# A change to a kernel

A Trainium2 kernel in raw Bass. Each change is traced through the code before it is run; then its result is given, and at the end why.

## The inputs

From the reference program:

~~~python
D_MODEL = 2048
BATCH = 1
SEQ = 256
DEPTH = 1
N_MEM = 256
NORM_EPS = 1e-6
SSD_WIDTH = D_MODEL // 2
SSD_HEAD_DIM = 64
SSD_HEADS = SSD_WIDTH // SSD_HEAD_DIM
SSD_GROUPS = 2
SSD_HEADS_PER_GROUP = SSD_HEADS // SSD_GROUPS
SSD_STATE = 128
SSD_CONV = 4
SSD_CHUNK = 128
SSD_CONV_DIM = SSD_WIDTH + 2 * SSD_GROUPS * SSD_STATE
SSD_IN = SSD_WIDTH + SSD_CONV_DIM + SSD_HEADS
RWKV_WIDTH = D_MODEL - SSD_WIDTH
RWKV_HEAD_DIM = 64
RWKV_HEADS = RWKV_WIDTH // RWKV_HEAD_DIM
RWKV_DECAY_RANK = 96
RWKV_AAA_RANK = 96
RWKV_GATE_RANK = 256
RWKV_IN = 3 * RWKV_WIDTH + RWKV_DECAY_RANK + RWKV_AAA_RANK + RWKV_GATE_RANK
RWKV_LN_EPS = 64e-5
MIX_WIDTH = SSD_WIDTH + RWKV_WIDTH
D_IN = SSD_IN + RWKV_IN
XATTN_HEADS = 4
XATTN_HEAD_DIM = D_MODEL // XATTN_HEADS
D_FF = 4 * D_MODEL
GRID_W = 64
CTX_LEN = 256
D_MIX = D_MODEL
HEAD_DIM = 128
NA_WIDTH = D_MIX // 2
NA_HEADS = NA_WIDTH // HEAD_DIM
NA_KH = 8
NA_KW = 16
FN_WIDTH = D_MIX // 4
FN_GROUPS = 4
HY_ORDER = 2
HY_BANDS = 16
def setup_inputs(seed=0):
    out = dict(first_inputs(seed))
    for name, value in second_inputs(seed + 1).items():
        if name != "x":
            out[name + "_2"] = value
    return out
def setup_inputs(seed=0):
    import zlib
    import numpy as np
    out = dict(_drawn_inputs(seed))
    spreads = {}
    factors = {'norm_mix_g': 2.709,
     'ssd_conv_b': 6.753,
     'ssd_norm_g': 4.999,
     'rwkv_w2': 7.308,
     'rwkv_a0': 4.184,
     'rwkv_k_k': 4.581,
     'rwkv_k_a': 3.123,
     'rwkv_ln_w': 8.0,
     'rwkv_ln_b': 8.0,
     'norm_x_g': 8.0,
     'norm_mem_g': 8.0,
     'norm_ffn_g': 3.398,
     'final_norm_g': 2.852,
     'norm1_g_2': 8.0,
     'norm2_g_2': 21.844,
     'na_rpb_2': 64.0,
     'hy_conv_b_2': 40.078,
     'hy_b1_2': 7.274,
     'hy_b2_2': 8.0,
     'hy_freq_2': 8.0,
     'hy_bias_2': 8.0,
     'mix_norm_g_2': 35.392,
     'ffn_conv_b_2': 24.304,
     'final_norm_g_2': 20.679}
    for name, (base, spread) in spreads.items():
        noise = np.random.default_rng([zlib.crc32(name.encode()), seed]).standard_normal(out[name].shape)
        drawn = base * np.exp(spread * noise) if base else spread * noise
        out[name] = jnp.asarray(drawn.astype(out[name].dtype))
    for name, factor in factors.items():
        out[name] = (out[name] * factor).astype(out[name].dtype)
    return out
~~~

## The kernel

This version passes the check below. Parts that the changes do not touch are left out, as marked.

~~~python
from contextlib import ExitStack
from itertools import accumulate, islice
import concourse.bass as bass
from concourse import mybir
F32 = mybir.dt.float32
F32R = mybir.dt.float32r
ACT = mybir.ActivationFunctionType
ALU = mybir.AluOpType
AX_X = mybir.AxisListType.X
ADD, SUB, MUL, MAX, MIN = ALU.add, ALU.subtract, ALU.mult, ALU.max, ALU.min
P = 128
T = 256
# ... lines 13 to 15 left out
NA0 = 8
WK = 2
# ... lines 18 to 29 stand in the diff
COLS = [("norm_mix_g", 16), ("conv_w", 48), ("conv_b", 12), ("ssd_g", 8), ("ssd_d", 8), ("dt_bias", 1),
        ("a_log", 1), ("mu", 28), ("w0", 8), ("a0", 8), ("k_k", 8), ("k_a", 8), ("r_k", 8), ("ln_w", 8),
# ... lines 32 to 38 left out
    out, at = {}, 0
# ... lines 40 to 46 left out
    def up(self, *points):
        self.n += self.by
        for point in points:
            self.points[point] = self.n
        return self.sem, self.by
    def at(self, *point):
        return self.sem, self.points.get(point[0] if len(point) == 1 else point, self.by)
# ... lines 54 to 78 left out
        self.parts, self.seen, self.due = list(parts), set(), 0.0
# ... lines 80 to 90 left out
    def beside(self, product, every=1.0):
        for weight in product:
            self.due = min(self.due, 0.0) + every * (1.0 if weight is None else weight)
            while self.due > 0 and self.parts:
                self.due -= self.step()
# ... lines 96 to 98 left out
    def rest(self):
        while self.parts:
            self.step()
def alternate(*parts):
    live = list(parts)
    while live:
        for part in list(live):
            got = next(part, "over")
            if got == "over":
                live.remove(part)
            yield None if got == "over" else got
def idle(n, weight=None):
    for _ in range(n):
        yield weight
def then(what, e):
    what(e)
    yield
def part(steps, n):
    for _ in range(n):
        yield next(steps)
def weave(main, extra, per):
    n = 0
    for weight in main:
        yield weight
        n += 1
        if n % per == 0:
            for other in islice(extra, 2):
                yield other
# ... lines 127 to 135 left out
def build(nc, A_, out):
    top = ExitStack()
    with top:
        counts = []
        def count(name, by=1):
            counts.append(Count(top.enter_context(nc.semaphore("s_" + name)), by))
# ... lines 142 to 144 left out
        def scope(side="left"):
            st = ExitStack()
            return st, lambda name, shape, dt=F32: st.enter_context(nc.sbuf_tensor(name, shape, dt, side=side))
        base, new = scope()
        PSUM = top.enter_context(nc.psum_tensor("psum", [P, 8, 512], F32))
# ... lines 150 to 154 left out
        MT = new("mats", [P, len(MATS) * P])
        MOD = new("mod", [P, 96, 2])
# ... lines 157 to 159 left out
        ident, ones, bones = (MT[:, i * P:(i + 1) * P] for i in range(3))
        s1, new = scope()
        HX = new("h1", [P, 16, 2 * T], F32R)
        HH, HL = HX[:, :, 0:T], HX[:, :, T:2 * T]
        sm, new = scope()
# ... lines 165 to 172 left out
        sb, new = scope()
# ... lines 174 to 177 left out
        sx, new = scope()
# ... lines 179 to 181 left out
        sp, new = scope()
        HF = new("hf", [P, 2, 2048])
# ... lines 184 to 192 left out
        rk, new = scope("right")
        RK = new("rk", [P, 28, T + 1])
        sc, new = scope()
# ... lines 196 to 211 left out
        sx, new = scope()
# ... lines 213 to 215 left out
        sx, new = scope()
# ... lines 217 to 234 left out
        xt, new = scope("right")
        XT = new("xt", [P, 16, T])
        r0, new = scope("right")
        GX = new("g", [P, 16, 2 * T], F32R)
        GH, GL = GX[:, :, 0:T], GX[:, :, T:2 * T]
        s4, new = scope()
        TM = new("tm4", [P, 8, T])
        ACC = new("acc4", [P, T])
        AC2 = new("acc4b", [P, T])
# ... lines 244 to 247 left out
        s5, new = scope()
# ... lines 249 to 253 left out
        r1, new = scope("right")
        CH = new("chi", [P, 16, T], F32R)
        CL = new("clo", [P, 16, T], F32R)
# ... lines 257 to 275 stand in the diff
        MS = new("ms", [P, 2, T])
# ... lines 277 to 300 stand in the diff
        SQA = new("sqa", [P, 2, T])
        RSA = new("rsa", [P, 2, T])
# ... lines 303 to 309 stand in the diff
        KXD = nc.dram_tensor("kx_scratch", (P, 16, T), F32).ap()
        VXD = nc.dram_tensor("vx_scratch", (P, 2, 2048), F32).ap()
        SPD = nc.dram_tensor("spec_scratch", (P, 4096), F32).ap()
        def col(name, j=0, rows=P):
            return PK[0:rows, off[name] + j:off[name] + j + 1]
# ... lines 315 to 317 left out
        hi, lo, mm = count("hi"), count("lo"), count("mm")
        ev_a, ev_v = count("evac_act"), count("evac_dve")
        ada = Stage(count, "ada")
        fn, spt, ssd, mem, rw, mx = (Stage(count, n) for n in ("fnorm", "spec", "ssd", "mem", "rwkv", "mix"))
        res, xat, ctx, ff1, sn = (Stage(count, n) for n in ("res", "xattn", "ctx", "ffn1", "norm2"))
        inn, nat, hyn, fou, mgd, ff2 = (Stage(count, n) for n in ("inner", "na", "hyena", "fourier", "merged", "ffn2"))
# ... lines 324 to 334 left out
        def plan(name, w, k0, kt, spans, by, together=1):
            PL[name] = []
            for group in [spans[:together]] + [[span] for span in spans[together:]]:
                ck = min(CS // group[0][1], 4)
                ids = [[] for _ in group]
                for (c0, n), mine in zip(group, ids):
                    PL[name].append((len(blocks_made), c0, n, mine))
                    blocks_made.append(by)
                for k in range(0, kt, ck):
                    m = min(ck, kt - k)
                    for (c0, n), mine in zip(group, ids):
                        mine.append(chunk(w, k0, k, m, c0, n))
                        yield
# ... lines 348 to 350 left out
        def cols(a, b, step=CN):
            return [(c, min(step, b - c)) for c in range(a, b, step)]
        def plan_ada(name, a, b):
            PL[name] = []
            for n in range(a, b):
                PL[name].append((n, []))
                for k in range(0, 16, 2):
                    PL[name][-1][1].append(chunk("ada_w_2", 0, k, 2, 512 * n, 512))
                    plain.add(len(chunks) - 1)
                    yield
        def made(steps):
            for _ in steps:
                pass
        PL = {}
        made(plan("in_ssd", "w_in", 0, 16, cols(0, 2560) + [(2560, 128)], "v"))
        made(plan("in_rwkv", "w_in", 0, 16, cols(2576, 5648, 256) + [(5648, 224), (5840, 256)], "v"))
        woven = plan_ada("ada1", 0, NA0)
# ... lines 368 to 370 left out
        made(plan("out", "w_out", 0, 16, cols(0, 2048, 256), "v", 2))
        made(plan("xq", "xattn_wq", 0, 16, cols(0, 2048, 256), "v"))
# ... lines 373 to 388 stand in the diff
            made(plan(f"dd{i}", "ffn_w_down_2", 11 * i, 11, cols(0, 2048, 256), "v"))
# ... lines 390 to 405 left out
        def product_done(e, name):
            e.wait_ge(*mm.at("chunk", final(name)))
        def tile_of(g, q):
            return PSUM[:, 2 * (g % 2) + q // 2, (q % 2) * T:(q % 2) * T + T]
# ... lines 410 to 416 left out
        def last_ends(e, name):
            for g, _, _, _ in PL[name][-2:]:
                e.wait_ge(*(ev_a if blocks_made[g] == "a" else ev_v).at("blk", g))
# ... lines 420 to 433 left out
        def stream(e, split, ahead, blocks, evac=None, post=None, carry=None, per=1, last=None):
# ... lines 435 to 452 left out
        def gemm_p(e, blocks, pairs, need, starts=None, carry=None):
# ... lines 454 to 482 left out
        def gemm_wide_p(e, blocks, X, need, carry=None):
# ... lines 484 to 536 left out
        def tok_tile(g, r, n):
            return PSUM[:, 2 * (g % 2) + r * n // 512, r * n % 512:r * n % 512 + n]
        def tok_stream(e, split, ahead, blocks, nr, evac=None, last=None):
            for bi, (g, c0, n, ids) in enumerate(blocks):
                for ci, (i, k0, m) in enumerate(ids):
                    split(e, reach(i, ahead))
                    if last and bi == len(blocks) - 1:
                        last(e, ci)
                    yield
                if evac:
                    for r in range(nr):
                        evac(e, g, r, bi, n, "blk" if r == nr - 1 else "part")
        def ada_first_g(e):
            e.memset(SF[:, 16:31, :], 0.0).then_inc(*ada.g.up("sf"))
        def ada_first_a(e):
# ... lines 552 to 556 left out
            e.activation(sf[:, 1, 0:16], cols_of("c_ctx", 0, 16), ACT.Silu).then_inc(*ada.a.up("sf"))
        def ada_first_v(e):
# ... lines 559 to 565 stand in the diff
                for j in range(4):
                    x = e.matmul(PSUM[:, ada_bank(n), 2 * j:2 * j + 2], mo[:, 128 * j:128 * j + 128], CB[:, :], start=True, stop=True)
                x.then_inc(*ada.p.up(("mod", n)))
# ... lines 569 to 589 left out
        def ada_a(e, name, mo, hi_to, weight=None):
# ... lines 591 to 602 left out
        def ada_v(e, name, lo_to, weight=None):
            def modulation(n):
                e.wait_ge(*ada.p.at("mod", n))
                e.tensor_tensor(MOD[:, 4 * n:4 * n + 4, :], PSUM[:, ada_bank(n), 0:8].rearrange("p (n c) -> p n c", c=2),
                                bc(cols_of("ada_b", 4 * n, 4), 2, [P, 4, 2]), ADD).then_inc(*ada.v.up(("mod", n)))
            for n, ids in PL[name]:
                for ci, (i, k0, m) in enumerate(ids):
                    lo_to(e, reach(i, 2))
                    if ci == 6 and n > PL[name][0][0]:
                        modulation(n - 1)
                    yield weight
            modulation(PL[name][-1][0])
# ... lines 615 to 1274 left out
            e.tensor_tensor(RT[:, :, :], RT[:, :, :], rr, MUL).then_inc(*rw.v.up(("rt", hf)))
# ... lines 1276 to 1656 left out
            e.tensor_tensor(HL[:, 4 * g:4 * g + 4, :], mixed_of(g), HH[:, 4 * g:4 * g + 4, :].bitcast(F32), SUB).then_inc(*mx.v.up(("lo", g)))
        def add_v(e, name, g, q, t, what, scale=None):
            e.wait_ge(*mm.at("tile", g, q))
            for n, half in enumerate((second_of(g, q), first_of(g, q))):
                if n:
                    e.wait_ge(*ev_v.now())
                if scale is None:
                    x = e.tensor_tensor(XT[:, t, :], half, XT[:, t, :], ADD)
# ... lines 1665 to 1670 stand in the diff
                e.wait_ge(*res.g.at(key, name, t - 2))
            e.activation(acc if t == 0 else sq[:, t % 2, :], XT[:, t, :], ACT.Square,
                         scale=1.0 if gain is None else gain(t)).then_inc(*res.a.up((key, name, t)))
# ... lines 1674 to 1688 left out
        def factor_p(e, name, acc, bank=4, key="acc"):
            e.wait_ge(*res.g.at(key, name, 15))
            e.matmul(PSUM[:, bank, 0:T], ones, acc, start=True, stop=True).then_inc(*res.p.up(("ss", key, name)))
# ... lines 1692 to 1787 left out
            e.scalar_tensor_tensor(r, r, 0.0, RS[:, 0, :], MAX, MUL).then_inc(*ev_v.up(("up", i, t)))
# ... lines 1789 to 1807 left out
            e.tensor_tensor(HL[:, t, :], RB[:, t % 4, :], HH[:, t, :].bitcast(F32), SUB).then_inc(*ff1.v.up(("lo", i, t)))
# ... lines 1809 to 1817 left out
        def ctx_gains_v(e):
            mod_gain(e, 0, "norm1_g", 16, 1).then_inc(*ctx.v.up())
            mod_gain(e, 1, "norm1_g", 16, 0).then_inc(*ctx.v.up())
# ... lines 1821 to 1839 stand in the diff
            e.activation(xb, xa, ACT.Sqrt, bias=col("eps6"), scale=1.0 / 2048).then_inc(*inn.a.up("xb"))
            yield
            yield from normed_a(e, inn, TM, GH, lambda j: GS[:, 1, j:j + 1], lambda j: MOD[:, j, 0:1])
            for _ in range(4):
# ... lines 1844 to 1849 stand in the diff
            e.tensor_tensor(xa, rx, rx, MUL).then_inc(*inn.v.up())
            e.wait_ge(*inn.v.now())
            e.wait_ge(*res.p.at("ss", "acc2", "dn3"))
# ... lines 1853 to 1861 left out
            for j in range(16):
                x = e.scalar_tensor_tensor(XT[:, j, :], XT[:, j, :], col("final_g", j), rx, MUL, MUL)
# ... lines 1864 to 1882 stand in the diff
        def fh_evac_a(e, g, q, t, what):
            e.wait_ge(*mm.at("tile", g, q))
            if t == 4:
                e.wait_ge(*fills.at("hpad"))
# ... lines 1887 to 1893 stand in the diff
            e.dma_start(BI[:, h % 2, :, :], A_["bias"][h].rearrange("(a p) t -> p a t", p=P)).then_inc(*d_bi[h % 2].up(("head", h)))
# ... lines 1895 to 1897 left out
            e.tensor_tensor(BI[:, h % 2, :, :], BI[:, h % 2, :, :], MS[:, :, :], ADD).then_inc(*nat.g.up(("bias", h)))
            for _ in range(8):
                yield
        def na_p(e, h):
            yield
# ... lines 1903 to 1910 stand in the diff
                e.matmul(PSUM[:, 4, :], QT2[:, h, 128 * qt:128 * qt + 128], K2[:, h, :], start=True, stop=True).then_inc(*nat.p.up(("qk", u)))
# ... lines 1912 to 1973 left out
        def fourier_p(e):
            for g in range(4):
# ... lines 1976 to 1982 stand in the diff
                    x = e.matmul(PSUM[:, 1 + 2 * (g % 2), T * tq:T * tq + T], FT[:, g, 128 * tq:128 * tq + 128], FC[:, 1024:1280],
                                 start=True, stop=True)
                x.then_inc(*fou.p.up(("ab", g)))
# ... lines 1986 to 1997 left out
        def fourier_a(e):
            for g in range(4):
                e.wait_ge(*fou.p.at("ab", g))
                e.activation(AB[:, :, g, :], PSUM[:, 1 + 2 * (g % 2), :].rearrange("p (q t) -> p q t", q=2), ACT.Copy).then_inc(*fou.a.up(("ab", g)))
                yield
            for g in range(4):
# ... lines 2004 to 2010 stand in the diff
                elif k == 8:
                    e.wait_ge(*fou.a.at("y", 3))
# ... lines 2013 to 2016 left out
                e.activation(TMX[:, :, :], Y2[:, k:k + 4, :], ACT.Square).then_inc(*mgd.a.up(("sq", k)))
                yield
# ... lines 2019 to 2047 stand in the diff
            e.reciprocal(RG[:, :], RG[:, :]).then_inc(*mgd.v.up())
            e.wait_ge(*mgd.v.now())
            for k in range(a_, b_, 4):
# ... lines 2051 to 2068 stand in the diff
                for i in (1, 0):
# ... lines 2070 to 2075 stand in the diff
                kr, ki = SPEC[:, 0, :, :], SPEC[:, 1, :, :]
# ... lines 2077 to 2080 left out
                e.tensor_tensor(YF[:, 1, :, :], z, ki, MUL).then_inc(*hyn.v.up(("yf", o)))
# ... lines 2082 to 2084 left out
                e.tensor_tensor(Q1[:, :, :], z, ki, MUL).then_inc(*hyn.v.up(("q1", o)))
                e.tensor_tensor(Q3[:, :, :], z, kr, MUL).then_inc(*hyn.v.up(("q3", o)))
# ... lines 2087 to 2090 left out
                for j in range(4):
                    u = HY[:, j, 1:T + 1]
                    e.wait_ge(*hyn.p.at("inv", o, j))
                    e.scalar_tensor_tensor(u, u, col("hy_bias", 4 * o + j), PSUM[:, 4 + j, 0:T], MUL, ADD).then_inc(*hyn.v.up())
                    e.wait_ge(*hyn.v.now())
# ... lines 2096 to 2105 stand in the diff
                    e.activation(ZK[:, tq, :], PSUM[:, 4 + tq, :], ACT.Copy).then_inc(*hyn.a.up(("zk", o, tq)))
                    yield
# ... lines 2108 to 2115 stand in the diff
                yield
                e.wait_ge(*hyn.v.at("q1", o))
# ... lines 2118 to 2122 left out
                yield
# ... lines 2124 to 2131 stand in the diff
                else:
                    e.wait_ge(*hyn.v.at("out", 0, 3))
# ... lines 2134 to 2150 left out
                for j in range(4):
                    for n in range(4):
                        ri, f = n // 2, n % 2
# ... lines 2154 to 2164 stand in the diff
            yield from normed_a(e, sn, TMA, GH, lambda j: GS[:, 2, j:j + 1], lambda j: MOD[:, 48 + j, 0:1])
# ... lines 2166 to 2172 stand in the diff
            gt = 11 * i + t
            e.wait_ge(*mm.at("tile", g, q))
# ... lines 2175 to 2233 left out
            e.tensor_tensor(FL[:, t, :], UB[:, t % 4, :], FH[:, t, :].bitcast(F32), SUB).then_inc(*ff2.v.up(("lo", gt)))
# ... lines 2235 to 2248 left out
        def tensor(e):
# ... lines 2250 to 2265 left out
            product = gemm_wide_p(e, PL["out"], HX, lambda e, k: e.wait_ge(*mx.v.at("lo", k // 4)))
# ... lines 2267 to 2278 left out
            for _ in gemm_wide_p(e, PL["xo"][2:], HX, lambda e, k: None):
                pass
# ... lines 2281 to 2335 stand in the diff
                for _ in gemm_wide_p(e, PL[f"dd{i}"], FX, lambda e, k: e.wait_ge(*ff2.v.at("lo", 11 * i + k))):
                    pass
            factor_p(e, "dd3", ACA[:, :])
        def vector(e):
            ada_first_v(e)
            lo_to = Ahead(split_lo)
# ... lines 2342 to 2391 left out
            side = Side(idle(6), norm_v(e, ctx, CX, TM, RS[:, 1, :], CH, CL, lambda j: GS[:, 0, j:j + 1],
# ... lines 2393 to 2437 stand in the diff
                    pass
                for _ in stream(e, lo_to, 2, PL[f"uu{i}"], lambda e, g, q, t, what: uu_evac_v(e, i, g, q, t, what),
# ... lines 2440 to 2451 left out
        def scalar(e):
            ada_first_a(e)
            hi_to = Ahead(split_hi)
# ... lines 2455 to 2502 left out
            side = Side(idle(6), norm_a(e, ctx, CX, TM, RS[:, 1, :], "eps6", CH, lambda j: GS[:, 0, j:j + 1],
# ... lines 2504 to 2559 stand in the diff
                    pass
# ... lines 2561 to 2570 left out
        def gpsimd(e):
# ... lines 2572 to 2604 left out
            for _ in norm_g(e, ctx, TM):
                pass
# ... lines 2607 to 2613 stand in the diff
                for _ in na_g(e, h):
# ... lines 2615 to 2654 left out
    def cols(v, n=None):
        v = np.asarray(v).reshape(-1)
        return np.ascontiguousarray(v.reshape(-1, 128).T)
# ... lines 2658 to 2667 left out
    parts = {
        "norm_mix_g": cols(a["norm_mix_g"]), "conv_w": tiles(a["ssd_conv_w"][0, :, 0]), "conv_b": cols(a["ssd_conv_b"]),
        "ssd_g": cols(a["ssd_norm_g"]), "ssd_d": cols(np.repeat(a["ssd_d"][0], 64)), "dt_bias": padded(a["ssd_dt_bias"]),
        "a_log": padded(a["ssd_a_log"]), "mu": mu, "w0": cols(a["rwkv_w0"]), "a0": cols(a["rwkv_a0"]),
        "k_k": cols(a["rwkv_k_k"]), "k_a": cols(a["rwkv_k_a"]), "r_k": cols(a["rwkv_r_k"]), "ln_w": cols(a["rwkv_ln_w"]),
        "ln_b": cols(a["rwkv_ln_b"]), "norm_x_g": cols(a["norm_x_g"]), "norm_mem_g": cols(a["norm_mem_g"]),
# ... lines 2674 to 2716 left out
    lo, hi = np.log(1e-2) / 1.5, np.log(1e-2) / 0.3
# ... lines 2718 to 2749 left out
~~~

## The check

Each version is built for the chip and then run in the instruction-level simulator with its race detector on. The run must end, and the outputs must be finite and agree with the reference within bounds. A version can fail by a data race, a semaphore race, a deadlock, NaN or inf, wrong values, a read of memory that it has not written, or a refusal by the build. The simulator fills memory that was never written with NaN and refuses most reads of bytes that still belong to an earlier tile.

## Change 1, to the kernel above

~~~diff
--- before.py
+++ after.py
@@ -18,12 +18,13 @@
 WV = 2
 WF = 4
 RSPEC = 0.5
+WC = 4
+RNA = 2.2
+RHY = 2.2
 WA = 0.15
 RW = 0.92
 ROUT = 1.5
-NA2 = 12
-NA3 = 15
-NA4 = 22
+NA2 = 20
 CN = 512
 XSC = 512.0 ** -0.5
 NSC = 128.0 ** -0.5
@@ -257,19 +258,22 @@
         s5, new = scope()
         CX = new("cx", [P, 16, T])
         RB = new("rb", [P, 4, T])
-        MO1 = RB[:, 0:2, :].rearrange("p a t -> p (a t)")
         s5.close()
         s4.close()
         s1.close()
+        kv, new = scope()
+        K2 = new("k2", [P, 8, 512])
+        V2 = new("v2", [P, 4, 1024])
         s6, new = scope()
         Y2 = new("y2", [P, 16, T])
         SM6 = new("sm6", [P, 8, 4])
         FT = new("ft", [P, 4, T])
         HY = new("hy", [P, 12, T + 2])
-        s6c, new = scope()
-        K2 = new("k2", [P, 8, 512])
-        V2 = new("v2", [P, 4, 1024])
         r1.close()
+        CA = new("ca", [P, 2, T])
+        RG = new("rg2", [P, T])
+        TMX = new("tmx", [P, 4, T])
+        MO2 = TMX[:, 0:2, :].rearrange("p a t -> p (a t)")
         s7, new = scope()
         QT2 = new("q2", [P, 8, T])
         BI = new("bi", [P, 2, 2, T])
@@ -277,24 +281,17 @@
         PP = new("pp", [P, 2, 512])
         PT2 = new("pt2", [P, 2, 4, T])
         s7.close()
-        s6c.close()
         s8, new = scope()
-        MO2 = new("mo_2", [P, CN])
         SPEC = new("spec2", [P, 2, 2, 512])
         DF = new("dft", [P, 4, 2, T])
         FC = new("fft", [P, 1280])
-        CA = new("ca", [P, 2, T])
-        RG = new("rg2", [P, T])
-        TMX = new("tmx", [P, 4, T])
-        s9, new = scope()
-        ZK = new("zk", [P, 2, 512])
-        YF = new("yf", [P, 2, 2, 512])
-        Q1 = new("q1", [P, 2, 512])
-        Q3 = new("q3", [P, 2, 512])
-        AB = new("ab", [P, 2, 4, T])
-        s9.close()
         s8.close()
         s6.close()
+        kv.close()
+        AB = K2[:, 0:4, :].rearrange("p a n -> p (a n)").rearrange("p (q g t) -> p q g t", q=2, t=T)
+        ZK, Q1 = K2[:, 4:6, :], K2[:, 6:8, :]
+        YF = V2[:, 0:2, :].rearrange("p a (c n) -> p a c n", c=2)
+        Q3 = V2[:, 2, :].rearrange("p (c n) -> p c n", c=2)
         s4, new = scope()
         TMA = new("tma", [P, 8, T])
         ACA = new("acca", [P, T])
@@ -303,7 +300,6 @@
         FX = new("h2", [P, 11, 2 * T], F32R)
         FH, FL = FX[:, :, 0:T], FX[:, :, T:2 * T]
         GA = new("ga", [P, 11, T])
-        MO3 = new("mo_3", [P, CN])
         GP = new("gp", [P, 4, T + 2])
         CV = new("cv", [P, 2, T])
         UB = new("ub", [P, 4, T])
@@ -373,16 +369,15 @@
         made(plan("xo", "xattn_wo", 0, 16, cols(0, 2048, 256), "v", 2))
         woven = plan_ada("ada2", NA0, NA2)
         for i in range(4):
-            made(weave(plan(f"up{i}", "ffn_w1", 0, 16, cols(2048 * i, 2048 * i + 2048, 256), "v"), woven if i == 2 else iter(()), WF))
-            made(weave(plan(f"dn{i}", "ffn_w2", 16 * i, 16, cols(0, 2048, 256), "v"), woven if i == 2 else iter(()), WF))
-        made(plan_ada("ada3", NA2, NA3))
-        made(plan("k2", "w_in_2", 0, 16, cols(1024, 2048, 256), "a"))
-        made(plan("v2", "w_in_2", 0, 16, cols(2048, 3072, 256), "a"))
+            made(weave(plan(f"up{i}", "ffn_w1", 0, 16, cols(2048 * i, 2048 * i + 2048, 256), "v"), woven if i else iter(()), WF))
+            made(weave(plan(f"dn{i}", "ffn_w2", 16 * i, 16, cols(0, 2048, 256), "v"), woven if i else iter(()), WF))
+        woven = plan_ada("ada3", NA2, 24)
+        for name, c in (("k2c", 1024), ("v2c", 2048), ("k2x", 1024), ("v2x", 2048)):
+            made(weave(plan(name, "w_in_2", 0, 16, cols(c, c + 1024, 256), "a"), woven, WC))
         made(plan("q2", "w_in_2", 0, 16, cols(0, 1024), "a"))
         made(plan("fh", "w_in_2", 0, 16, cols(3072, 5120), "a"))
-        made(plan_ada("ada4", NA3, NA4))
-        made(plan("out2", "w_out_2", 0, 16, cols(0, 2048, 256), "v"))
-        made(plan_ada("ada5", NA4, 24))
+        made(plan("outa", "w_out_2", 0, 8, cols(0, 2048, 256), "v"))
+        made(plan("outb", "w_out_2", 8, 8, cols(0, 2048, 256), "v", 2))
         for i in range(4):
             made(plan(f"ga{i}", "ffn_w_up_2", 0, 16, cols(1408 * i, 1408 * i + 1408, 256), "v"))
             made(plan(f"uu{i}", "ffn_w_up_2", 0, 16, cols(5632 + 1408 * i, 5632 + 1408 * i + 1408, 256), "v"))
@@ -559,7 +554,7 @@
             e.wait_ge(*d_mt.at("all"))
             e.reduce_max(CB[:, :], ident.rearrange("p (c r) -> p r c", r=32)[:, 0:2, :], AX_X).then_inc(*ada.v.up("comb"))
         def ada_bank(n):
-            return 1 + 2 * (n % 2) if n < NA0 else 6 + n % 2 if n < NA2 else 2 * (n % 2)
+            return 6 + n % 2 if NA0 <= n < NA2 else 1 + 2 * (n % 2)
         def ada_p(e, name, mo, weight=None):
             def gather(n):
                 e.wait_ge(*ada.a.at("mo", n))
@@ -1665,6 +1660,9 @@
                 else:
                     x = e.scalar_tensor_tensor(XT[:, t, :], half, scale(t), XT[:, t, :], MUL, ADD)
                 x.then_inc(*(ev_v.up((what, g), ("x", name, t)) if n else ev_v.up()))
+        def first_part_v(e, g, q, t, what):
+            e.wait_ge(*mm.at("tile", g, q))
+            e.scalar_tensor_tensor(XT[:, t, :], tile_of(g, q), MOD[:, 32 + t, 0:1], XT[:, t, :], MUL, ADD).then_inc(*ev_v.up((what, g)))
         def squares_a(e, name, t, acc, sq, key, gain=None):
             e.wait_ge(*ev_v.at("x", name, t))
             if t > 2:
@@ -1821,19 +1819,9 @@
             e.wait_ge(*ctx.v.now())
             e.tensor_tensor(GS[:, 1, :], GS[:, 1, :], cols_of("final_g", 0, 16), MUL).then_inc(*ctx.v.up("gains"))
             e.wait_ge(*ctx.v.now())
-        def inner_p(e):
-            factor_p(e, "dn3", ACC[:, :])
-            factor_p(e, "dn3", AC2[:, :], 5, "acc2")
-            yield
-            yield
-            for _ in range(4):
-                yield
-            for _ in range(8):
-                yield
-            for _ in range(4):
-                yield
         def inner_a(e):
             xa, xb = SQ2[:, 0, :], SQ2[:, 1, :]
+            yield from idle(2)
             factor_a(e, "dn3", RS[:, 0, :])
             yield
             e.wait_ge(*inn.v.at("xa"))
@@ -1844,6 +1832,7 @@
                 yield
         def inner_v(e):
             rx, xa, xb = RS[:, 0, :], SQ2[:, 0, :], SQ2[:, 1, :]
+            yield from idle(2)
             factor_v(e, "dn3", rx)
             yield
             e.wait_ge(*res.v.now())
@@ -1864,19 +1853,12 @@
                 if j % 4 == 3:
                     x.then_inc(*inn.v.up(("x", j // 4)))
                     yield
-        def inner_g(e):
-            yield
-            yield
-            for _ in range(12):
-                yield
-            for _ in range(4):
-                yield
-        def k2_evac_a(e, g, q, t, what):
+        def k2_evac_a(e, half, g, q, t, what):
             e.wait_ge(*mm.at("tile", g, q))
-            e.activation(K2[:, t // 2, T * (t % 2):T * (t % 2) + T], tile_of(g, q), ACT.Copy).then_inc(*ev_a.up((what, g), "k2"))
-        def v2_evac_a(e, g, r, bi, n, what):
+            e.activation(K2[:, t, T * half:T * half + T], tile_of(g, q), ACT.Copy).then_inc(*ev_a.up((what, g), ("k2", half)))
+        def v2_evac_a(e, half, g, r, bi, n, what):
             e.wait_ge(*mm.at("tile", g, r))
-            e.activation(V2[:, r, n * bi:n * bi + n], tok_tile(g, r, n), ACT.Copy).then_inc(*ev_a.up((what, g), "v2"))
+            e.activation(V2[:, 2 * half + r, n * bi:n * bi + n], tok_tile(g, r, n), ACT.Copy).then_inc(*ev_a.up((what, g), ("v2", half)))
         def q2_evac_a(e, g, q, t, what):
             e.wait_ge(*mm.at("tile", g, q))
             e.activation(QT2[:, t, :], tile_of(g, q), ACT.Copy).then_inc(*ev_a.up((what, g), ("q2", t)))
@@ -1887,7 +1869,7 @@
             e.activation(FT[:, t, :] if t < 4 else HY[:, t - 4, 1:T + 1], tile_of(g, q), ACT.Copy).then_inc(*ev_a.up((what, g), ("fh", t)))
         def na_g(e, h):
             if h == 0:
-                product_done(e, "v2")
+                product_done(e, "v2x")
                 e.dma_start(MS[:, :, :].rearrange("p a t -> p (a t)"), A_["namask"]).then_inc(*d_ms.up("all"))
             if h > 1:
                 e.wait_ge(*nat.v.at("s", 2 * (h - 2) + 1))
@@ -1903,8 +1885,9 @@
             for qt in range(2):
                 u = 2 * h + qt
                 if u == 0:
-                    e.wait_ge(*ev_a.at("k2"))
-                    e.wait_ge(*ev_a.at("v2"))
+                    e.wait_ge(*ev_a.at("v2", 1))
+                    e.wait_ge(*ev_a.at("k2", 0))
+                    e.wait_ge(*ev_a.at("v2", 0))
                 else:
                     e.wait_ge(*nat.v.at("s", u - 1))
                 e.wait_ge(*ev_a.at("q2", h))
@@ -1976,7 +1959,6 @@
                 if g == 0:
                     e.wait_ge(*d_fc.at("all"))
                     e.wait_ge(*ev_a.at("fh", 15))
-                    e.wait_ge(*mgd.a.at("rt", 0))
                 if g > 1:
                     e.wait_ge(*fou.a.at("ab", g - 2))
                 for tq in range(2):
@@ -2004,7 +1986,7 @@
                 e.wait_ge(*fou.p.at("y", g))
                 e.activation(Y2[:, 8 + g, :], PSUM[:, 1 + 2 * (g % 2), 0:T], ACT.Copy).then_inc(*fou.a.up(("y", g)))
                 yield
-        def merged_a(e, a_, b_, n):
+        def group_a(e, a_, b_, n, bank):
             for k in range(a_, b_, 4):
                 if k == 0:
                     e.wait_ge(*nat.a.at("y", 7))
@@ -2019,29 +2001,17 @@
             e.wait_ge(*mgd.p.at("ss", b_ - 4))
             if a_:
                 e.wait_ge(*mgd.v.at("scaled", a_ - 4))
-            e.activation(RG[:, :], PSUM[:, 1, 0:T], ACT.Sqrt, bias=col("eps6"), scale=1.0 / n).then_inc(*mgd.a.up(("rt", a_)))
+            e.activation(RG[:, :], PSUM[:, bank, 0:T], ACT.Sqrt, bias=col("eps6"), scale=1.0 / n).then_inc(*mgd.a.up(("rt", a_)))
+            yield
+        def group_p(e, a_, b_, n, bank):
             for k in range(a_, b_, 4):
                 yield
-                e.wait_ge(*mgd.v.at("scaled", k))
-                e.activation(GH[:, k:k + 4, :], Y2[:, k:k + 4, :], ACT.Copy).then_inc(*mgd.a.up(("hi", k)))
-                yield
-            yield
-        def merged_p(e, a_, b_, n):
-            for k in range(a_, b_, 4):
                 e.wait_ge(*mgd.a.at("sq", k))
-                if k == 8:
-                    e.wait_ge(*fou.a.at("y", 3))
-                if k == 12:
-                    e.wait_ge(*mgd.a.at("rt", 8))
-                yield
                 for j in range(4):
-                    x = e.matmul(PSUM[:, 1, 0:T], ones, TMX[:, j, :], start=k == a_ and j == 0, stop=k + j == b_ - 1)
+                    x = e.matmul(PSUM[:, bank, 0:T], ones, TMX[:, j, :], start=k == a_ and j == 0, stop=k + j == b_ - 1)
                 x.then_inc(*mgd.p.up(("ss", k)))
-            for k in range(a_, b_, 4):
-                yield
-                yield
-            yield
-        def merged_v(e, a_, b_, n):
+            yield
+        def group_v(e, a_, b_, n, bank):
             for k in range(a_, b_, 4):
                 yield
             e.wait_ge(*mgd.a.at("rt", a_))
@@ -2051,18 +2021,19 @@
                 for j in range(k, k + 4):
                     x = e.scalar_tensor_tensor(Y2[:, j, :], Y2[:, j, :], col("mix_g", j), RG[:, :], MUL, MUL)
                 x.then_inc(*mgd.v.up(("scaled", k)))
-                yield
-                yield
-                e.wait_ge(*mgd.a.at("hi", k))
-                e.tensor_tensor(GL[:, k:k + 4, :], Y2[:, k:k + 4, :], GH[:, k:k + 4, :].bitcast(F32), SUB).then_inc(*mgd.v.up(("lo", k)))
-            yield
-        def merged_g(a_, b_):
-            return idle(3 * ((b_ - a_) // 4) + 1)
-        def hyena_v(e):
-            for j in range(12):
+            yield
+        def merged_high(e, k):
+            if k < 8:
+                e.wait_ge(*mm.at("chunk", PL["fh"][-1][3][k // 2 + 1][0]))
+            e.wait_ge(*mgd.v.at("scaled", k))
+            e.activation(GH[:, k:k + 4, :], Y2[:, k:k + 4, :], ACT.Copy).then_inc(*mgd.a.up(("hi", k)))
+        def merged_low(e, k):
+            e.wait_ge(*mgd.a.at("hi", k))
+            e.tensor_tensor(GL[:, k:k + 4, :], Y2[:, k:k + 4, :], GH[:, k:k + 4, :].bitcast(F32), SUB).then_inc(*mgd.v.up(("lo", k)))
+        def conv_v(e, a_, b_):
+            for j in range(a_, b_):
                 b = CA[:, j % 2, :]
-                if j == 0:
-                    e.wait_ge(*ev_a.at("fh", 15))
+                e.wait_ge(*ev_a.at("fh", 4 + j))
                 if j > 1:
                     e.wait_ge(*hyn.a.at("conv", j - 2))
                 e.tensor_scalar(b, HY[:, j, 2:T + 2], col("hy_cw", 24 + j), None, MUL).then_inc(*hyn.v.up())
@@ -2070,6 +2041,13 @@
                     e.wait_ge(*hyn.v.now())
                     e.scalar_tensor_tensor(b, HY[:, j, i:i + T], col("hy_cw", 12 * i + j), b, MUL, ADD).then_inc(*hyn.v.up(("conv", j)))
                 yield
+        def conv_a(e, a_, b_):
+            for j in range(a_, b_):
+                e.wait_ge(*hyn.v.at("conv", j))
+                e.activation(HY[:, j, 1:T + 1], CA[:, j % 2, :], ACT.Identity, bias=col("hy_cb", j)).then_inc(*hyn.a.up(("conv", j)))
+                yield
+        def hyena_v(e):
+            yield from conv_v(e, 8, 12)
             for o in range(2):
                 yield
                 yield
@@ -2096,10 +2074,7 @@
                     e.tensor_tensor(u if o == 0 else Y2[:, 12 + j, :], u, HY[:, 4 + 4 * o + j, 1:T + 1], MUL).then_inc(*hyn.v.up(("out", o, j)))
                     yield
         def hyena_a(e):
-            for j in range(12):
-                e.wait_ge(*hyn.v.at("conv", j))
-                e.activation(HY[:, j, 1:T + 1], CA[:, j % 2, :], ACT.Identity, bias=col("hy_cb", j)).then_inc(*hyn.a.up(("conv", j)))
-                yield
+            yield from conv_a(e, 8, 12)
             for o in range(2):
                 for tq in range(2):
                     e.wait_ge(*hyn.p.at("zt", o, tq))
@@ -2108,8 +2083,6 @@
                 for _ in range(7):
                     yield
         def hyena_g(e):
-            for j in range(12):
-                yield
             for o in range(2):
                 yield
                 yield
@@ -2124,8 +2097,7 @@
                 for j in range(4):
                     yield
         def hyena_p(e):
-            for j in range(12):
-                yield
+            yield from idle(4)
             for o in range(2):
                 if o == 0:
                     e.wait_ge(*hyn.a.at("conv", 11))
@@ -2154,11 +2126,6 @@
                         x = e.matmul(PSUM[:, 4 + j, 0:T], YF[:, ri, f, 128 * j:128 * j + 128], DF[:, 2 + ri, f, :], start=n == 0, stop=n == 3)
                     x.then_inc(*hyn.p.up(("inv", o, j)))
                     yield
-        def second_p(e):
-            factor_p(e, "out2", ACA[:, :])
-            yield
-            for _ in range(12):
-                yield
         def second_a(e):
             factor_a(e, "out2", RSA[:, 0, :])
             yield
@@ -2166,7 +2133,7 @@
         def second_v(e):
             factor_v(e, "out2", RSA[:, 0, :])
             e.wait_ge(*res.v.now())
-            product_done(e, "out2")
+            product_done(e, "outb")
             yield
             yield from normed_v(e, sn, XT, TMA, RSA[:, 0, :], GH, GL, None, True)
         def gate_evac_a(e, i, g, q, t, what):
@@ -2281,55 +2248,56 @@
             side = Side(idle(6), norm_p(e, ctx, TM, lambda e: e.wait_ge(*res.a.at("rt", "xo"))))
             extra = ada_p(e, "ada2", MO4, WA)
             for i in range(4):
-                if i == 2:
+                if i == 1:
                     xat.ended(e)
+                here = extra if i else iter(())
                 side.beside(weave(gemm_wide_p(e, PL[f"up{i}"], GX, lambda e, k: None if i else e.wait_ge(*res.v.at("lo", "xo", k)),
                                               (lambda e, ci: ci == 3 and factor_p(e, "xo", ACC[:, :])) if i == 0 else None),
-                                  extra if i == 2 else iter(()), WF))
+                                  here, WF))
                 side.beside(weave(gemm_wide_p(e, PL[f"dn{i}"], HX, lambda e, k: e.wait_ge(*ff1.v.at("lo", i, k))),
-                                  extra if i == 2 else iter(()), WF))
-                if i == 2:
+                                  here, WF))
+                if i == 3:
                     made(extra)
             side.rest()
-            side = Side(inner_p(e))
+            def inner_sums(e, ci):
+                if ci == 1:
+                    factor_p(e, "dn3", ACC[:, :])
+                    factor_p(e, "dn3", AC2[:, :], 5, "acc2")
+            def ctx_ready(e, k):
+                e.wait_ge(*ctx.v.at("lo", 3))
+            extra = ada_p(e, "ada3", MO2, WA)
             last_ends(e, "dn3")
-            side.beside(ada_p(e, "ada3", MO1))
-            side.rest()
-            e.wait_ge(*inn.v.at("lo", 3))
-            e.wait_ge(*ctx.v.at("lo", 3))
-            e.wait_ge(*ada.v.at("mod", NA3 - 1))
-            for _ in gemm_p(e, PL["k2"], [(GH, GL), (CH, CL)], lambda e, k: None):
-                pass
-            for _ in gemm_tok_p(e, PL["v2"], [(GH, GL, slice(0, 128)), (GH, GL, slice(128, 256)),
-                                              (CH, CL, slice(0, 128)), (CH, CL, slice(128, 256))], lambda e, k: None):
-                pass
+            made(weave(gemm_p(e, PL["k2c"], [(CH, CL)], ctx_ready, None, inner_sums), extra, WC))
+            made(weave(gemm_tok_p(e, PL["v2c"], [(CH, CL, slice(0, 128)), (CH, CL, slice(128, 256))], lambda e, k: None), extra, WC))
+            made(weave(gemm_p(e, PL["k2x"], [(GH, GL)], lambda e, k: e.wait_ge(*inn.v.at("lo", k // 4))), extra, WC))
+            made(weave(gemm_tok_p(e, PL["v2x"], [(GH, GL, slice(0, 128)), (GH, GL, slice(128, 256))], lambda e, k: None), extra, WC))
+            made(extra)
+            e.wait_ge(*ada.v.at("mod", 23))
             side = Side()
             for b in range(2):
-                side.beside(gemm_p(e, PL["q2"][b:b + 1], [(GH, GL)], lambda e, k: None), 1.7)
+                side.beside(gemm_p(e, PL["q2"][b:b + 1], [(GH, GL)], lambda e, k: None), RNA)
                 side.parts += [na_p(e, h) for h in range(4 * b, 4 * b + 4)]
-            side.beside(gemm_p(e, PL["fh"], [(GH, GL)], lambda e, k: None), 1.7)
+            side.parts.append(group_p(e, 0, 8, 1024, 7))
+            side.beside(gemm_p(e, PL["fh"][:3], [(GH, GL)], lambda e, k: None), RNA)
             side.rest()
+            made(gemm_p(e, PL["fh"][3:], [(GH, GL)], lambda e, k: None))
             def rest():
-                yield from merged_p(e, 0, 8, 1024)
                 yield from fourier_p(e)
-                yield from merged_p(e, 8, 12, 512)
+                yield from group_p(e, 8, 12, 512, 1)
+                yield
             nat.ended(e)
-            last_ends(e, "fh")
-            side = Side(alternate(rest(), hyena_p(e)), merged_p(e, 12, 16, 512))
-            side.beside(ada_p(e, "ada4", MO2[:, :]))
+            e.wait_ge(*mgd.a.at("rt", 0))
+            side = Side(alternate(rest(), hyena_p(e)), group_p(e, 12, 16, 512, 4), idle(1))
+            side.beside(gemm_p(e, PL["outa"], [(GH, GL)], lambda e, k: e.wait_ge(*mgd.v.at("lo", 4 * (k // 4)))), RHY)
+            e.wait_ge(*fou.a.at("y", 3))
+            e.wait_ge(*mgd.a.at("rt", 8))
+            product = gemm_wide_p(e, PL["outb"], GX[:, 8:16, :], lambda e, k: e.wait_ge(*mgd.v.at("lo", 8 + 4 * (k // 4))))
+            side.beside(part(product, 2), RHY)
             side.rest()
-            e.wait_ge(*mgd.a.at("rt", 12))
-            e.wait_ge(*ada.v.at("mod", NA4 - 1))
-            for _ in gemm_wide_p(e, PL["out2"], GX, lambda e, k: e.wait_ge(*mgd.v.at("lo", 4 * (k // 4)))):
-                pass
-            side = Side(second_p(e))
-            last_ends(e, "out2")
-            side.beside(ada_p(e, "ada5", MO3[:, :]))
-            side.rest()
-            e.wait_ge(*sn.v.at("lo", 3))
-            e.wait_ge(*ada.v.at("mod", 23))
+            made(product)
+            factor_p(e, "out2", ACA[:, :])
             for i in range(4):
-                for _ in gemm_wide_p(e, PL[f"ga{i}"], GX, lambda e, k: None):
+                for _ in gemm_wide_p(e, PL[f"ga{i}"], GX, lambda e, k: None if i else e.wait_ge(*sn.v.at("lo", k // 4))):
                     pass
                 for _ in gemm_wide_p(e, PL[f"uu{i}"], GX, lambda e, k: None):
                     pass
@@ -2393,45 +2361,51 @@
                                         lambda j: MOD[:, j, 1:2], None, ctx_gains_v))
             extra = ada_v(e, "ada2", lo_to, WA)
             for i in range(4):
+                here = extra if i else iter(())
                 side.beside(weave(stream(e, lo_to, 2, PL[f"up{i}"], lambda e, g, q, t, what: up_evac_v(e, i, g, q, t, what),
                                          lambda e, t: up_post_v(e, i, t), xo_carry if i == 0 else None),
-                                  extra if i == 2 else iter(()), WF))
+                                  here, WF))
                 side.beside(weave(stream(e, lo_to, 2, PL[f"dn{i}"], lambda e, g, q, t, what: add_v(e, f"dn{i}", g, q, t, what), None,
                                          lambda e, ci: ci < 2 and up_post_v(e, i, 14 + ci)),
-                                  extra if i == 2 else iter(()), WF))
-                if i == 2:
+                                  here, WF))
+                if i == 3:
                     made(extra)
             side.rest()
             side = Side(inner_v(e))
-            side.beside(ada_v(e, "ada3", lo_to))
+            extra = ada_v(e, "ada3", lo_to, WA)
+            side.beside(weave(stream(e, lo_to, 2, PL["k2c"]), extra, WC))
+            side.beside(weave(tok_stream(e, lo_to, 2, PL["v2c"], 2), extra, WC))
             side.rest()
-            for _ in stream(e, lo_to, 2, PL["k2"]):
-                pass
-            for _ in tok_stream(e, lo_to, 2, PL["v2"], 4):
-                pass
+            made(weave(stream(e, lo_to, 2, PL["k2x"]), extra, WC))
+            made(weave(tok_stream(e, lo_to, 2, PL["v2x"], 2), extra, WC))
+            made(extra)
             side = Side()
             for b in range(2):
-                side.beside(stream(e, lo_to, 2, PL["q2"][b:b + 1]), 1.7)
+                side.beside(stream(e, lo_to, 2, PL["q2"][b:b + 1]), RNA)
                 side.parts += [na_v(e, h) for h in range(4 * b, 4 * b + 4)]
-            side.beside(stream(e, lo_to, 2, PL["fh"]), 1.7)
+            side.parts.append(group_v(e, 0, 8, 1024, 7))
+            side.beside(stream(e, lo_to, 2, PL["fh"][:3]), RNA)
+            side.rest()
+            side = Side(conv_v(e, 0, 8))
+            side.beside(stream(e, lo_to, 2, PL["fh"][3:], last=lambda e, ci: ci in (3, 5) and merged_low(e, 2 * ci - 6)))
             side.rest()
             def rest():
-                yield from merged_v(e, 0, 8, 1024)
                 yield from idle(8)
-                yield from merged_v(e, 8, 12, 512)
+                yield from group_v(e, 8, 12, 512, 1)
+                merged_low(e, 8)
+                yield
             nat.ended(e)
-            side = Side(alternate(rest(), hyena_v(e)), merged_v(e, 12, 16, 512))
-            side.beside(ada_v(e, "ada4", lo_to))
+            side = Side(alternate(rest(), hyena_v(e)), group_v(e, 12, 16, 512, 4), then(lambda e: merged_low(e, 12), e))
+            side.beside(stream(e, lo_to, 2, PL["outa"], first_part_v), RHY)
+            product = stream(e, lo_to, 2, PL["outb"],
+                             lambda e, g, q, t, what: add_v(e, "out2", g, q, t, what, lambda t: MOD[:, 32 + t, 0:1]))
+            side.beside(part(product, 2), RHY)
             side.rest()
             mod_gain(e, 2, "norm2_g", 64, 0).then_inc(*sn.v.up("gain"))
             mgd.ended(e)
             hyn.ended(e)
-            for _ in stream(e, lo_to, 2, PL["out2"],
-                            lambda e, g, q, t, what: add_v(e, "out2", g, q, t, what, lambda t: MOD[:, 32 + t, 0:1])):
-                pass
-            side = Side(second_v(e))
-            side.beside(ada_v(e, "ada5", lo_to))
-            side.rest()
+            made(product)
+            made(second_v(e))
             for i in range(4):
                 for _ in stream(e, lo_to, 2, PL[f"ga{i}"], lambda e, g, q, t, what: gate_evac_v(e, i, g, q, t, what),
                                 lambda e, t: gate_post_v(e, i, t)):
@@ -2504,56 +2478,61 @@
                                         lambda j: MOD[:, j, 1:2], lambda e: e.wait_ge(*d_cx.at("all"))))
             extra = ada_a(e, "ada2", MO4, hi_to, WA)
             for i in range(4):
-                if i == 2:
+                here = extra if i else iter(())
+                if i == 1:
                     side.rest()
                     ctx.ended(e)
                 side.beside(weave(stream(e, hi_to, 3, PL[f"up{i}"], lambda e, g, q, t, what: up_evac_a(e, i, g, q, t, what),
                                          lambda e, t: up_post_a(e, i, t), xo_carry if i == 0 else None),
-                                  extra if i == 2 else iter(()), WF))
+                                  here, WF))
                 side.beside(weave(stream(e, hi_to, 3, PL[f"dn{i}"], None, (lambda e, t: both_squares_a(e, t)) if i == 3 else None,
                                          lambda e, ci: ci < 2 and up_post_a(e, i, 14 + ci)),
-                                  extra if i == 2 else iter(()), WF))
-                if i == 2:
+                                  here, WF))
+                if i == 3:
                     made(extra)
             side.rest()
             for t in range(14, 16):
                 both_squares_a(e, t)
             ff1.ended(e)
             side = Side(inner_a(e))
-            side.beside(ada_a(e, "ada3", MO1, hi_to))
+            extra = ada_a(e, "ada3", MO2, hi_to, WA)
+            side.beside(weave(stream(e, hi_to, 3, PL["k2c"], lambda e, g, q, t, what: k2_evac_a(e, 1, g, q, t, what)), extra, WC))
+            side.beside(weave(tok_stream(e, hi_to, 3, PL["v2c"], 2, lambda e, *tile: v2_evac_a(e, 1, *tile)), extra, WC))
             side.rest()
             inn.ended(e)
-            product_done(e, "ada3")
-            for _ in stream(e, hi_to, 3, PL["k2"], k2_evac_a, None, None, 2):
-                pass
-            for _ in tok_stream(e, hi_to, 3, PL["v2"], 4, v2_evac_a):
-                pass
+            made(weave(stream(e, hi_to, 3, PL["k2x"], lambda e, g, q, t, what: k2_evac_a(e, 0, g, q, t, what)), extra, WC))
+            made(weave(tok_stream(e, hi_to, 3, PL["v2x"], 2, lambda e, *tile: v2_evac_a(e, 0, *tile)), extra, WC))
+            made(extra)
             side = Side()
             for b in range(2):
-                side.beside(stream(e, hi_to, 3, PL["q2"][b:b + 1], lambda e, g, q, t, what: q2_evac_a(e, g, q, 4 * b + t, what)), 1.7)
+                side.beside(stream(e, hi_to, 3, PL["q2"][b:b + 1], lambda e, g, q, t, what: q2_evac_a(e, g, q, 4 * b + t, what)), RNA)
                 side.parts += [na_a(e, h) for h in range(4 * b, 4 * b + 4)]
-            side.beside(stream(e, hi_to, 3, PL["fh"], fh_evac_a), 1.7)
+            side.parts.append(group_a(e, 0, 8, 1024, 7))
+            side.beside(stream(e, hi_to, 3, PL["fh"][:3], fh_evac_a), RNA)
+            side.rest()
+            side = Side(conv_a(e, 0, 8))
+            side.beside(stream(e, hi_to, 3, PL["fh"][3:], lambda e, g, q, t, what: fh_evac_a(e, g, q, 12 + t, what),
+                               last=lambda e, ci: ci in (3, 5) and merged_high(e, 2 * ci - 6)))
             side.rest()
             def rest():
-                yield from merged_a(e, 0, 8, 1024)
                 yield from fourier_a(e)
-                yield from merged_a(e, 8, 12, 512)
+                yield from group_a(e, 8, 12, 512, 1)
+                merged_high(e, 8)
+                yield
             nat.ended(e)
-            product_done(e, "fh")
-            side = Side(alternate(rest(), hyena_a(e)), merged_a(e, 12, 16, 512))
-            side.beside(ada_a(e, "ada4", MO2[:, :], hi_to))
+            side = Side(alternate(rest(), hyena_a(e)), group_a(e, 12, 16, 512, 4), then(lambda e: merged_high(e, 12), e))
+            side.beside(stream(e, hi_to, 3, PL["outa"]), RHY)
+            product = stream(e, hi_to, 3, PL["outb"], None, lambda e, t: squares_a(e, "out2", t, ACA[:, :], SQA, "acc"))
+            side.beside(part(product, 2), RHY)
             side.rest()
             mgd.ended(e)
             hyn.ended(e)
             fou.ended(e)
-            for _ in stream(e, hi_to, 3, PL["out2"], None, lambda e, t: squares_a(e, "out2", t, ACA[:, :], SQA, "acc")):
-                pass
+            made(product)
             for t in range(14, 16):
                 squares_a(e, "out2", t, ACA[:, :], SQA, "acc")
-            side = Side(second_a(e))
             e.wait_ge(*sn.v.at("gain"))
-            side.beside(ada_a(e, "ada5", MO3[:, :], hi_to))
-            side.rest()
+            made(second_a(e))
             for i in range(4):
                 for _ in stream(e, hi_to, 3, PL[f"ga{i}"], lambda e, g, q, t, what: gate_evac_a(e, i, g, q, t, what),
                                 lambda e, t: gate_post_a(e, i, t)):
@@ -2607,7 +2586,6 @@
             for t in range(16):
                 both_squares_g(e, t)
             inn.ended(e)
-            product_done(e, "ada3")
             e.memset(HY[:, :, 0:1], 0.0).then_inc(*fills.up())
             e.memset(HY[:, :, T + 1:T + 2], 0.0).then_inc(*fills.up("hpad"))
             for h in range(8):
~~~

### Trace

1. The hunks, in order.
- Constants: `WC`, `RNA`, `RHY` new; `NA2` 12→20.
- `K2`, `V2` get their own scope `kv` below `s6`; `MO1`, `MO3` go.
- `CA`, `RG`, `TMX` move into `s6`; `MO2` becomes a view of `TMX`.
- `AB`, `ZK`, `Q1` become views of `K2`; `YF`, `Q3` views of `V2`.
- Plans: ada2 woven into up/dn 1..3; ada3 (20..23) into k2c, v2c, k2x, v2x; out2 split into `outa`, `outb`.
- `ada_bank`: banks 1/3 for n ≥ 20.
- `first_part_v` new; `inner_p`, `inner_g`, `second_p` go; `idle(2)` added.
- K2/V2 evacuation by half; `na_g`, `na_p` waits renamed.
- `merged_*` split into `group_*` (bank argument), `merged_high`, `merged_low`; `conv_*` split off.
- The engine programs are rewired; scalar drops `product_done` for ada3 and fh, gpsimd for ada3.

2. New layout. Left stack, old: Y2, SM6, FT, HY, K2, V2, then `s7`; `s8` started at K2's address. New: K2 (16384 B), V2 (16384 B), Y2, SM6, FT, HY, CA, RG, TMX, then `s7` and `s8` at one address. Growth under `s7` is 2048+1024+4096 = 7168 B. The total cannot be formed from the printed lines.

3. Views. `AB` takes K2[0:4], 2048 floats = 2×4×256. `ZK`, `Q1` take 4:6 and 6:8, `YF` is [P,2,2,512], `Q3` [P,2,512]. They are disjoint and match the old shapes. `AB` is written after `fou.p.at("ab", g)`, and TensorE passed `nat.ended(e)` first. `ZK` follows `hyn.p`; `Q1`, `YF` are written after VectorE's `nat.ended(e)`. Those waits order the reuse.

4. Who wrote K2's bytes before, and is k2c's evacuation ordered after them? `s1`, `s4`, `s5` close just before `kv`, so K2+V2 (32768 B) lie on `HX` (16×512×4 = 32768 B) exactly. ScalarE runs `ff1.ended(e)` and waits `mm.at("tile", g, q)` of k2c, issued after dn3's matmuls. The Trainium skill, "TensorE: Matmul & The Clock Gate", states that matmuls finish in program order. HX's readers are therefore done.

5. Where does the rest fall? Y2 starts where `s4` started. `s4` holds TM (8192), ACC, AC2 (1024 each) and the lines 244–247 left out (RS, SQ2, MO4 probably among them); then `s5`. Y2 covers 16384 B, FT 4096, HY 12×258×4 = 12384. `s5` is opened twice, at left-out line 248 and at `CX`, `RB` (16384+4096). `MO2` starts 16384+128+4096+12384+2048+1024 = 36064 B above the base of `s4`. With `s4` at 10240 B plus the hidden tiles and `CX`+`RB` 20480 B above it, `MO2` lies near RB or above it. CX and RB are finished by `ctx.ended`, `ff1.ended` on ScalarE before `ada_a(e, "ada3", MO2, ...)`. Those two waits cover the writer.

6. GpSimd's dropped `product_done(e, "ada3")`. It made the HY pad memsets wait for ada3's last chunk. The memsets now follow only `inn.ended(e)`. HY spans 20608..32992 above the base of `s4`, which overlaps CX and possibly RB. RB's last readers are `ff1.v.up(("lo", i, t))` on VectorE, before `inner_v`, whose increments GpSimd awaits. ScalarE's RB accesses precede `ff1.ended` and `inner_a`. MO2 is now outside HY, so the removed wait has no object.

7. PSUM during k2c. `tile_of(g, q)` with blocks of 256 columns uses q = 0,1: bank 0 or 2. `tok_tile` with n = 256, r = 0,1: r·n//512 = 0, banks 0/2. ada3 uses `1 + 2*(n%2)`: n = 20→1, 21→3, 22→1, 23→3. `inner_sums` writes banks 4 and 5 at ci == 1. `last_ends(e, "dn3")` waits for the last two dn3 blocks, which used banks 0..3 through `first_of`/`second_of`. Before q2 (512 columns, q up to 3, banks 0..3) TensorE waits `ada.v.at("mod", 23)`, which frees banks 1 and 3.

8. Deadlock at `inner_sums`? It waits `res.g.at("acc", "dn3", 15)`, fed by `both_squares_a` for t = 14, 15, issued by ScalarE before k2c. `idle(2)` delays `factor_a` and `factor_v` to step 3, after the chunks for ci 0, 1 are split. With ck = min(CS//256, 4) and 16 k, a block has at least 4 chunks, so ci == 1 occurs. No cycle forms.

9. Weave counts. With 4 chunks a block, each 1024-column product gives 16 yields; every 4th pulls 2 ada steps, 8 per product, 32 in four. ada3 has 4×8 = 32 steps. ada2 has 12×8 = 96; six products of 8×4 = 32 yields give 16 each, 96. Both sums match exactly.

10. Modulation timing. `GS[:,0]`, `GS[:,1]` need MOD up to 31 (n < 8). `first_part_v` reads MOD 32..47 (n 8..11) and norm2 reads 48..79 (n 12..19), all finished with ada2 on VectorE, many waits earlier.

11. K2 halves. k2c writes `K2[:, t, 256:512]`, k2x 0:256, matching the old t%2 order (GH first). V2 rows 2,3 come from CH, rows 0,1 from GH, as before. `na_p` waits `("v2", 0)`, the last of these.

12. `group_*(0, 8, 1024, 7)`. `TMX` aliases `MO2`; its readers ended before `ada.v.at("mod", 23)`, and `group_a` waits `nat.a.at("y", 7)`, far downstream. Bank 7 is written after `mgd.a.at("sq", 0)`, which follows the last head's copy. Whether na_v still touches bank 7 lies in lines 1912–1973, left out.

13. `merged_high(e, 2*ci-6)`: ci = 3→k = 0, waits chunk index 1; ci = 5→k = 4, index 3. If a 512-column chunk holds 2 k, chunks 0,1 cover GH 0..3 and 2,3 cover 4..7, so the overwritten rows are finished; `CS` is left out, and ci = 5 fits this count. `merged_low` follows through `mgd.a.at("hi", k)`. For k = 8, 12 no fh wait is printed, but `fou.a.at("y", 3)` and the hyena chain descend from matmuls after fh.

14. The `s8` loads. `SPEC`, `DF`, `FC` overlay `s7`, including QT2. In the old layout they overlaid K2 and V2, so their loads already follow attention; the issuing lines are left out.

15. outa against fourier. outa has 256 columns: banks 0/2. Fourier uses 1/3, hyena 4..7; `mgd.a.at("rt", 0)` frees bank 7. `ev_a.at("fh", 15)` at g = 0 frees banks 1 and 3. `group_p(8, 12, ..., 1)` lost its `fou.a.at("y", 3)` wait, but `("sq", 8)` is issued after ScalarE's own wait on that point. `group_p(12, 16, ..., 4)` follows `("sq", 12)`, behind the hyena outputs (wait left out). outb uses banks 0..3 after `y 3` and `rt 8`.

16. Pacing. outa yields 8×2 = 16 times at 2.2, about 35 steps. `alternate` needs fourier 8 + group 2 + 1 + end = 12 turns, about 24 steps, so `rt 8` is issued before TensorE waits on it. The first two outb chunks cover k 0..7 for the first block of the pair or k 0..3 for both; the group of two gives k 0..3 twice, needing `lo 8` only. `hyena_p` idles 4, matching 4 conv steps.

17. ScalarE's dropped `product_done(e, "fh")` guarded the GH writes; step 13 now covers GH. `conv_a` rewrites HY after `hyn.v.at("conv", j)`, with `ev_a.at("fh", 4+j)` per j; the pads are ordered through `fills.at("hpad")` at t == 4. TMA, ACA now overlay K2/V2; `squares_a` for out2 runs in post after `hyn.ended`, `fou.ended`, unless a post falls inside `part(product, 2)`, which ends within the first block.

18. Weighing. No printed line yields a certain fault. The riskiest new access is the write of `GH` during fh's last block, closed by `mm.at("chunk", PL["fh"][-1][3][k // 2 + 1][0])`. Remaining exposure is a race in the new overlays or a space refusal from 7168 B of growth. The forecast is a pass.

Verdict before the run: it passes the check (chance of passing: 57 in 100).

### Result

The version failed with a data race.

~~~text
RaceCondition: Single-core race (core 0)
READ(clo) without proper synchronization with prior op WRITE(tmx) which is Activation instruction #1227, but this READ is only synchronized with Activation instructions through #1224.
Prior Instruction I-33462 : ACT Activation wait:S[s_ada_pe]>=20 out=[dt.float32@tmx_set:[[1024, 128], [1, 512]]] in=[dt.float32@psum_set+512:[[4096, 128], [1, 512]], 0, 1, 0] func=ActivationFunctionType.Copy  update:S[s_ada_act]++1
Current Instruction I-16278 :  PE Matmult out=[dt.float32@psum_set:[[4096, 128], [1, 256]]] in=[dt.float32r@whi0_set+256:[[1024, 128], [1, 256]], dt.float32r@clo_set+256:[[4096, 128], [1, 128]]] start_tensor_calc=False stop_tensor_calc=False tile_size=(128, 128) tile_position=(0, 0) 
~~~

## Trying a fix

The message says that ScalarE instruction #1227 wrote a 512-float row into `tmx` from PSUM offset 512, bank 1, and that a TensorE matmul read `clo` with ScalarE known only through #1224. Count 20 and bank 1 fit ada3's first copy into `MO2`. The 128-column `clo` operand is `CL` in v2c. The change puts `TMX` after `r1.close()`, so it may grow over `CH`/`CL`; the new v2c still reads them while the woven ada3 writes `MO2`. Steps 5 and 6 compared `MO2` only with left-side tiles. A wait would preserve no data: `MO2` needs bytes apart from `CH`/`CL`. `FT` is placed before `r1.close()`, is first written in fh, and its last two rows likely lie on the finished `CX`. Moving `r1.close()` would cost space, and `HY` has GpSimd's pad writes. No other printed early write uses a tile placed after that close.

~~~diff
--- before.py
+++ after.py
@@ -274,5 +274,5 @@
         RG = new("rg2", [P, T])
         TMX = new("tmx", [P, 4, T])
-        MO2 = TMX[:, 0:2, :].rearrange("p a t -> p (a t)")
+        MO2 = FT[:, 2:4, :].rearrange("p a t -> p (a t)")
         s7, new = scope()
         QT2 = new("q2", [P, 8, T])
~~~

`FT[:, 2:4, :]` holds exactly 512 floats, adds no bytes and cannot share space with `CH` or `CL`. ScalarE passed `ctx.ended` before writing it, and fh's first evacuation follows TensorE's wait for modulation 23. The risk is a hidden tile of `s4` reaching 18560 bytes above its base, which would need over 8320 hidden bytes. Later overlays and the reordered tail have not been exercised by a passing run, so a second fault is quite possible. A pass is slightly favoured. Chance of passing: 60 in 100.

The patched version passed the check.

The pass confirms, in the simulator and not on a chip, that moving `MO2` cures the fault and keeps the weave. It gives up nothing printed. "A wait would preserve no data" is false for a write held until v2c's last `CL` read; that order would keep the data but delay ada3's copies. The wait could not safely go in front of the copy where it now stands: ScalarE runs in order, and if v2c splits or evacuations that TensorE still needs come behind the copy, the two engines wait for each other. The lines that place the copy inside `ada_a` are left out, so the copy would have to be shown to stand behind that work, or be moved there. That `FT`'s last rows lie on `CX` remains a guess at left-out sizes.

## Why change 1 failed

The rule comes from the code and the message: a closed scope's bytes are handed out again, whoever still reads them. The earlier kernel had the same `r1.close()`, but ada3 used `MO1` in `RB`, and tiles allocated later were written after v2.

A chip would be harmed too (not run): the Trainium skill, "Trainium Architecture — The Big Picture", states that engines synchronize only through semaphores, so later v2c matmuls could read overwritten `CL`.

The trace in hindsight. Step 5 went wrong: "`MO2` lies near RB or above it ... Those two waits cover the writer." Its offset of 36064 B is right, but it compared `MO2` only with earlier tenants of the left stack. No step visited `r1.close()`, printed directly before `CA`, `RG` and `TMX`, or asked who still reads `CH` and `CL`. The exact overlap needs sizes that are left out, but the unguarded reuse was visible and should have led the risks in step 18. Step 12 checked the `TMX`/`MO2` alias only against later users. Step 5 also calls the first `s5, new = scope()` left out; it is printed. The patched version passed, so the space refusal that step 18 feared did not occur and the first fault hid no second one that this check finds.

To carry over. When a buffer's first write moves earlier, or a view is re-pointed to another tile, list every scope closed before that tile's allocation, on both SBUF sides. Check that the last reads and writes of those scopes' tiles, where they can share bytes with it, are ordered before the new first write.
